# A change to a kernel

A Trainium2 kernel in Tile. Each change is traced through the code before it is run; then its result is given, and at the end why.

## The inputs

From the reference program:

~~~python
D_MODEL = 1024
BATCH = 1
SEQ = 512
DEPTH = 2
GRID_W = 64
CTX_LEN = 256
N_MOD = 9
FFN_HIDDEN = 2816
NORM_EPS = 1e-6
ROPE_THETA = 10000.0
Q_BLOCK = 128
DIFF_HEADS = 4
DIFF_HD = 64
MLA_HEADS = 4
MLA_Q_RANK = 256
MLA_KV_RANK = 128
MLA_NOPE = 128
MLA_ROPE = 64
MLA_V = 128
MLA_SCALE = (MLA_NOPE + MLA_ROPE) ** -0.5
SSD_HEADS = 16
SSD_HD = 64
SSD_INNER = SSD_HEADS * SSD_HD
SSD_GROUPS = 4
SSD_STATE = 128
SSD_CONV = 5
SSD_CHUNK = 128
NA_HEADS = 8
NA_HD = 64
NA_WIN_R = 8
NA_WIN_C = 16
DIFF_W = DIFF_HEADS * 2 * DIFF_HD
MLA_OUT = MLA_HEADS * MLA_V
AB_SIZES = (DIFF_W, DIFF_W, DIFF_W, MLA_Q_RANK, MLA_KV_RANK, MLA_ROPE)
IN_AB = DIFF_W * 3 + MLA_Q_RANK + MLA_KV_RANK + MLA_ROPE
MIX_AB = DIFF_W + MLA_OUT
SSD_CONV_CH = SSD_INNER + 2 * SSD_GROUPS * SSD_STATE
NA_W = NA_HEADS * NA_HD
CD_SIZES = (SSD_INNER, SSD_CONV_CH, 2 * SSD_HEADS, NA_W, NA_W, NA_W)
IN_CD = SSD_INNER + SSD_CONV_CH + 2 * SSD_HEADS + 3 * NA_W
MIX_CD = SSD_INNER + NA_W
~~~

The reference program's inputs, by name, type and shape:

~~~text
x: float32 [1, 512, 1024]
c: float32 [1, 1024]
ctx: float32 [1, 256, 1024]
c_ctx: float32 [1024]
w_mod: float32 [2, 1024, 9216]
b_mod: float32 [2, 9216]
g_ffn1: float32 [2, 1024]
w_ffn1_in: float32 [2, 1024, 5632]
w_ffn1_out: float32 [2, 2816, 1024]
g_mix: float32 [2, 1024]
g_ffn2: float32 [2, 1024]
w_ffn2_in: float32 [2, 1024, 5632]
w_ffn2_out: float32 [2, 2816, 1024]
ab_w_in: float32 [1, 1024, 1984]
ab_lam_q1: float32 [1, 64]
ab_lam_k1: float32 [1, 64]
ab_lam_q2: float32 [1, 64]
ab_lam_k2: float32 [1, 64]
ab_g_subln: float32 [1, 128]
ab_g_q: float32 [1, 256]
ab_w_uq: float32 [1, 256, 768]
ab_g_kv: float32 [1, 128]
ab_w_ukv: float32 [1, 128, 1024]
ab_w_out: float32 [1, 1024, 1024]
cd_w_in: float32 [1, 1024, 4640]
cd_conv_w: float32 [1, 5, 2048]
cd_conv_b: float32 [1, 2048]
cd_dt_bias: float32 [1, 2, 16]
cd_a_log: float32 [1, 2, 16]
cd_d_skip: float32 [1, 2, 16]
cd_g_norm: float32 [1, 1024]
cd_rpb: float32 [1, 8, 15, 31]
cd_w_out: float32 [1, 1536, 1024]
g_final: float32 [1024]
~~~

## The kernel

This version passes the check below. Parts that the changes do not touch are left out, as marked.

~~~python
import math
from contextlib import ExitStack, nullcontext
import numpy as np
import concourse.bass as bass
import concourse.tile as tile
from concourse import mybir
F32 = mybir.dt.float32
F32R = mybir.dt.float32r
BF16 = mybir.dt.bfloat16
AF = mybir.ActivationFunctionType
ALU = mybir.AluOpType
AX = mybir.AxisListType
P = 128
D = 1024
KD = D // P
NX = 512
NC = 256
T = NX + NC
FF = 2816
NFT = FF // P
EPS = 1e-6
GRID_W = 64
SLOT = 776
NU = 38
STREAMS = ((0, 0, NX), (1, NX, NC))
FINE = ((0, 0, 256), (0, 256, 256), (1, NX, NC))
def fine(streams):
    return FINE if len(streams) == 2 else FINE[:2]
class Acc:
    def __init__(self, parts):
        self.parts = parts
    def at(self, m, c0, n):
        for (p0, ap) in self.parts:
            if p0 <= c0 and c0 + n <= p0 + ap.shape[-1]:
                return ap[:m, c0 - p0:c0 - p0 + n]
        raise AssertionError
    def pieces(self, total):
        out = []
        for (p0, ap) in self.parts:
            n = min(ap.shape[-1], total - p0)
            if n > 0:
                out.append((p0, n, ap[:, :n]))
        return out
MLA_SCALE = 192.0 ** -0.5
LAMBDA_INIT = 0.8 - 0.6 * math.exp(0.0)
ROT = [(i + 16) % 32 for i in range(32)]
CONST_COLS = 128 + 256 + 2 + 128
class Hybrid:
    def __init__(self, es, tc, a):
        self.tc, self.nc, self.a = tc, tc.nc, a
        pool = lambda n, b, **k: es.enter_context(tc.tile_pool(name=n, bufs=b, **k))
# ... lines 52 to 56 left out
        self.psm = pool("sm", 6)
        self.pps = pool("ps", 2, space=bass.MemoryType.PSUM)
        self.ppb = pool("pb", 4, space=bass.MemoryType.PSUM)
        self.pd = pool("dr", 1, space=bass.MemoryType.DRAM)
        self.wmod = {}
        self.wsrcs, self.wq = [], []
        self.held = 0
        self.bg, self.due, self.rate = [], 0.0, 0.0
    def u(self, n=T, dt=F32, name="u"):
        t = self.pu.tile([P, SLOT], dt, tag="u", name=name)
        return t[:, :n]
    def sm(self, n, name, bufs=None, dt=F32):
        k = {} if bufs is None else {"bufs": bufs}
        return self.psm.tile([P, n], dt, tag=f"sm_{name}", name=name, **k)
    def ps(self, name="ps"):
        return self.pps.tile([P, 1024], F32, tag="ps", name=name)
    def pb(self, name="pb"):
        return self.ppb.tile([P, 512], F32, tag="pb", name=name)
    def wraw(self, src):
        n = src.shape[-1]
        r = self.pwr.tile([P, 1024], F32, tag="wr", name="wraw")[:, :n]
        if self.held:
            self.held -= 1
            with self.tc.issue_after(self.gate.ins):
                self.nc.sync.dma_start(r, src)
        else:
            self.nc.sync.dma_start(r, src)
        return r
    def wload(self, src, pool=False):
        nc = self.nc
        n = src.shape[-1]
        r = self.wraw(src)
        H = self.pwh.tile([P, 1024], F32R, tag="wH", name="wH")[:, :n]
        L = self.pwh.tile([P, 1024], F32R, tag="wL", name="wL")[:, :n]
        nc.scalar.copy(H, r)
        (nc.gpsimd if pool else nc.vector).tensor_tensor(L, r, H.bitcast(F32), ALU.subtract)
        return H, L
    def wfeed(self, srcs):
        self.wsrcs.extend(srcs)
    def wahead(self, n):
        while len(self.wq) < n and self.wsrcs:
            self.wq.append(self.wload(self.wsrcs.pop(0)))
    def wtake(self, n):
        self.wahead(n)
        out, self.wq = self.wq[:n], self.wq[n:]
        return out
    def mm3(self, out, l, r, start, stop):
        mm = self.nc.tensor.matmul
        mm(out, l[0], r[0], start=start, stop=False)
        mm(out, l[0], r[1], start=False, stop=False)
        mm(out, l[1], r[0], start=False, stop=stop)
    def acc2(self, name):
        return Acc([(0, self.ps(name))])
    def acc2b(self, name):
        return Acc([(0, self.pb(name)), (NX, self.pb(name))])
    def accs(self, n, name):
        return [self.acc2(name) if i < 2 else self.acc2b(name) for i in range(n)]
    def proj_k(self, blocks, streams, rhs, nk, ready):
        for k in range(nk):
            next(ready)
            for acc, (WH, WL), w0, wk, m in blocks:
                lo = w0 + wk * k
                for (s, c0, n) in streams:
                    self.mm3(acc.at(m, c0, n), (WH[:, lo:lo + m], WL[:, lo:lo + m]),
                             (rhs[0][k][:, c0:c0 + n], rhs[1][k][:, c0:c0 + n]), k == 0, k == nk - 1)
    def proj(self, blocks, streams, rhs, nk, ks=None):
        for (s, c0, n) in streams:
            for k in ks or range(nk):
                for acc, (WH, WL), w0, wk, m in blocks:
                    lo = w0 + wk * k
                    self.mm3(acc.at(m, c0, n), (WH[:, lo:lo + m], WL[:, lo:lo + m]),
                             (rhs[0][k][:, c0:c0 + n], rhs[1][k][:, c0:c0 + n]), k == 0, k == nk - 1)
    def split(self, src, H, L, pool=False):
        nc = self.nc
        nc.scalar.copy(H, src)
        (nc.gpsimd if pool else nc.vector).tensor_tensor(L, src, H.bitcast(F32), ALU.subtract)
    def evac_split(self, src, H, L, scale=None):
        nc = self.nc
        if scale is None:
            nc.scalar.copy(H, src)
            nc.vector.tensor_tensor(L, src, H.bitcast(F32), ALU.subtract)
        else:
            nc.scalar.activation(H, src, AF.Identity, scale=scale)
            nc.vector.scalar_tensor_tensor(L, src, scale, H.bitcast(F32), ALU.mult, ALU.subtract)
    def tick(self, n):
        self.due += n
        while self.due >= 1 and self.bg:
            self.due -= 1
            self.bg.pop(0)()
        self.due = min(self.due, 1.0)
    def pipeline(self, items):
        active = []
        def step():
            for g in list(reversed(active)):
                try:
                    next(g)
                except StopIteration:
                    active.remove(g)
        for it in items:
            if callable(it):
                it()
            else:
                active.append(it)
                step()
        while active:
            step()
    def load(self):
        nc, a = self.nc, self.a
        c = self.pc
        self.cst = c.tile([P, CONST_COLS], F32, name="cst")
        nc.scalar.dma_start(self.cst, a["consts"])
        self.ident = self.cst[:, 0:128]
        self.tri2 = self.cst[:, 128:384]
        self.sel = self.cst[:, 384:386]
        self.ones = self.cst[:, 386:514]
        self.x = c.tile([P, KD, T], F32, name="x")
        self.bmod = c.tile([P, 2, 9, KD], F32, name="bmod")
        nc.scalar.dma_start(self.bmod, a["bmod"])
        self.gcol = c.tile([P, 7, KD], F32, name="gcol")
        nc.scalar.dma_start(self.gcol, a["gcol"])
        self.neghalf = c.tile([P, 8], F32, name="neghalf")
        nc.gpsimd.memset(self.neghalf, -0.5)
        self.mod = [c.tile([P, 9, KD, 2], F32, name=f"mod{l}") for l in range(2)]
        self.gsc = c.tile([P, 6, KD, 2], F32, name="gsc")
        self.half = c.tile([P, 4, KD, 2], F32, name="half")
    def load_small(self):
        nc, a, c = self.nc, self.a, self.pc
        self.absmall = c.tile([P, 8], F32, name="absmall")
        nc.scalar.dma_start(self.absmall, a["absmall"])
        self.convw = c.tile([P, 16, 6], F32, name="convw")
        nc.scalar.dma_start(self.convw, a["convw"])
        self.rows = c.tile([P, 3, 32], F32, name="rows")
        nc.scalar.dma_start(self.rows, a["cdrows"].unsqueeze(0).to_broadcast((P, 3, 32)))
    def load_x(self):
        for k in range(KD):
            self.nc.sync.dma_start(self.x[:, k], self.a["xT"][:, k])
    def silu_c(self):
        nc, a = self.nc, self.a
        cc = self.sm(KD * 2, "ccol", 1)
        nc.scalar.dma_start(cc, a["ccol"])
        self.sc = self.pc.tile([P, KD, 32], F32, name="sc")
        nc.gpsimd.memset(self.sc, 0.0)
        nc.scalar.activation(self.sc[:, :, 0:2], cc.rearrange("p (k s) -> p k s", s=2), AF.Silu)
    def silu_rows(self):
        nc, a = self.nc, self.a
        self.cb = []
        for s in range(2):
            row = []
            for h in range(2):
                t = self.u(512, name="cb")
                nc.scalar.dma_start(t, a["crow"][s:s + 1, h * 512:(h + 1) * 512].to_broadcast((P, 512)))
                nc.scalar.activation(t, t, AF.Silu)
                row.append(t)
            self.cb.append(row)
    def mod_load(self, dt):
        self.wmod[dt] = []
        for k0, nk in ((0, 3), (3, 3), (6, 2)):
            r = self.u(nk * 256, name="wmod")
            self.gate = self.nc.sync.dma_start(r, self.a["wmodA"][dt][:, k0 * 256:(k0 + nk) * 256])
            self.wmod[dt].append((k0, nk, r))
    def mod_first(self, dt):
        nc = self.nc
        acc = self.pb("modacc")
        for k0, nk, r in self.wmod.pop(dt):
# ... lines 221 to 232 left out
    def gscale(self, l, which, dt=None):
        sl = slice(0, KD) if dt is None else slice(dt, dt + 1)
        n = sl.stop - sl.start
        gi = which * 2 + l
        ns = 1 if l == 1 and which == 2 else 2
        self.nc.vector.scalar_tensor_tensor(
            self.gsc[:, gi, sl, :ns], self.mod[l][:, 3 * which + 1, sl, :ns], 1.0,
            self.gcol[:, gi, sl].unsqueeze(2).to_broadcast([P, n, ns]), ALU.add, ALU.mult)
    def half_scale(self, l, which):
        i = l * 2 + which
        ns = 1 if l == 1 and which == 1 else 2
        self.nc.vector.tensor_scalar(self.half[:, i, :, :ns], self.mod[l][:, 2 + 6 * which, :, :ns], 0.5, None, ALU.mult)
# ... lines 245 to 248 left out
        acc = self.sm(4, "modp", 4)
# ... lines 250 to 257 left out
    def queue_mods(self, l, js):
        self.silu_rows()
        both = lambda j: l == 0 or j < 5
        for j in js:
            for dt in range(KD):
                self.bg.append(lambda l=l, j=j, dt=dt: self.mod_block(l, j, dt, (0, 1) if both(j) else (0,)))
            if j % 3 == 1:
                self.bg.append(lambda l=l, j=j: self.gscale(l, j // 3))
            elif j in (2, 8):
                self.bg.append(lambda l=l, j=j: self.half_scale(l, j // 6))
    def rstd(self, srcs, c0, n, count, eps):
        nc = self.nc
        nt = n // P
        ss = self.pb("ss")
        last = len(srcs) - 1
        for i, src in enumerate(srcs):
            for t in range(nt):
                nc.tensor.matmul(ss[:, 2 * t:2 * t + 2], src[:, c0 + t * P:c0 + (t + 1) * P], self.ones[:, 0:2],
                                 start=i == 0 and (t == 0 or last == 0), stop=i == last and (t == nt - 1 or last == 0))
        v = self.sm(8, "v")[:, :nt]
        nc.vector.tensor_scalar(v, ss[:, 0:2 * nt].rearrange("p (t two) -> p t two", two=2)[:, :, 0],
                                1.0 / count, eps, ALU.mult, ALU.add)
        r = self.sm(8, "r")[:, :nt]
        nc.gpsimd.tensor_tensor(r, v, self.neghalf[:, :nt], ALU.pow)
        return r
    def spread(self, r, n):
        bc = self.pb("bc") if n <= 512 else self.ps("bc")
        for t in range(n // P):
            self.nc.tensor.matmul(bc[:, t * P:(t + 1) * P], r[:, t:t + 1].to_broadcast([P, P]), self.ident, start=True, stop=True)
        return bc[:, :n]
    def norm_begin(self):
        self.acc = self.u(T, name="acc")
        self.sql = self.u(T, name="sql")
    def norm_add(self, k, c0, n):
        nc = self.nc
        x, sl = self.x[:, k, c0:c0 + n], slice(c0, c0 + n)
        if k == 0:
            nc.scalar.activation(self.acc[:, sl], x, AF.Square)
        elif k == KD - 1:
            nc.scalar.activation(self.sql[:, sl], x, AF.Square)
        else:
            sq = self.u(n, name="sq")
            nc.scalar.activation(sq, x, AF.Square)
            nc.vector.tensor_tensor(self.acc[:, sl], self.acc[:, sl], sq, ALU.add)
    def norm_next(self, l, which, streams):
        self.nrm = (l, which, fine(streams))
        self.hH = self.hL = None
        self.stats = {}
    def norm_stat(self, ci):
        s, c0, n = self.nrm[2][ci]
        self.stats[ci] = self.rstd((self.acc, self.sql), c0, n, D, EPS)
    def norm_apply(self, ci):
        nc = self.nc
        l, which, chunks = self.nrm
        s, c0, n = chunks[ci]
        bc = self.spread(self.stats.pop(ci), n)
# ... lines 314 to 323 left out
        ts = {}
        def scaled(k):
            ts[k] = self.u(n, name="nt")
            nc.vector.scalar_tensor_tensor(ts[k], self.x[:, k, c0:c0 + n], self.gsc[:, gidx, k, s:s + 1], bc, ALU.mult, ALU.mult)
        for k in range(2):
            scaled(k)
        for k in range(KD):
            t, shift = ts.pop(k), self.mod[l][:, shift_j, k, s:s + 1]
            H, L = self.hH[k][:, c0:c0 + n], self.hL[k][:, c0:c0 + n]
# ... lines 333 to 336 left out
    def head(self, blocks):
        chunks = self.nrm[2]
        h = (self.hH, self.hL)
        last = len(chunks) - 1
        for ci, ch in enumerate(chunks):
            if ci < last:
                self.proj(blocks, [ch], h, KD)
                if ci == 0:
                    self.norm_apply(last)
            else:
                self.proj(blocks, [ch], h, KD, range(0, 4))
                for b in blocks:
                    self.proj([b], [ch], h, KD, range(4, KD))
    def norm_first(self):
# ... lines 351 to 354 left out
        bc = self.spread(self.rstd((self.acc,), 0, T, D, EPS), T)
        def scaled(k):
            t = self.u(T, name="nt")
            for (s, c0, n) in STREAMS:
                self.mark = nc.vector.scalar_tensor_tensor(t[:, c0:c0 + n], self.x[:, k, c0:c0 + n], self.gsc[:, 0, k, s:s + 1],
                                                           bc[:, c0:c0 + n], ALU.mult, ALU.mult)
            return t
        def ready():
# ... lines 363 to 366 left out
            for k in range(KD):
# ... lines 368 to 376 left out
                for (s, c0, n) in STREAMS:
                    H = self.hH[k][:, c0:c0 + n]
# ... lines 379 to 382 left out
    def resid(self, acc, d, ch, scal, norm):
        s, c0, n = ch
        xs = self.x[:, d, c0:c0 + n]
        self.nc.vector.scalar_tensor_tensor(xs, acc.at(P, c0, n), scal[:, d, s:s + 1], xs, ALU.mult, ALU.add)
        if norm and n == 256 and d >= KD - 3:
            self.norm_add(d, c0, n)
    def out_proj(self, nk, rhs, streams, scal, norm):
        if norm:
            self.norm_begin()
        ntail = 3 if norm else 0
        tot = sum(st[2] for st in streams)
        for d in range(KD - ntail):
            w = self.wtake(1)[0]
            self.wahead(1)
            acc = self.acc2("po")
            for st in streams:
                self.proj([(acc, w, 0, P, P)], [st], rhs, nk)
                self.resid(acc, d, st, scal, False)
            self.tick(self.rate)
            if norm:
                self.norm_add(d, 0, tot)
        if norm:
            self.norm_next(*norm)
            self.tick(1000)
            tail = range(KD - ntail, KD)
            w = self.wtake(ntail)
            accs = self.accs(ntail, "po")
            chunks = fine(streams)
            for ci, ch in enumerate(chunks):
                for i, d in enumerate(tail):
                    if ci and i == ntail - 1:
                        self.norm_stat(ci - 1)
                    self.proj([(accs[i], w[i], 0, P, P)], [ch], rhs, nk)
                    self.resid(accs[i], d, ch, scal, True)
                if ci:
                    self.norm_apply(ci - 1)
            self.wahead(1)
            self.norm_stat(len(chunks) - 1)
    def ffn_feed(self, l, which):
        win, wout = self.a[f"win{l}{which}"], self.a[f"wout{l}{which}"]
        f0 = 0
        for nf in (8, 7, 7):
            self.wfeed([win[2 * f0 + j] for j in range(2 * nf)])
            self.wfeed([wout[d][:, f0 * P:(f0 + nf) * P] for d in range(KD)])
            f0 += nf
    def ffn(self, l, which, streams, rate, norm, feed, ready=None):
# ... lines 429 to 432 left out
        for gi, nf in enumerate((8, 7, 7)):
# ... lines 434 to 437 left out
            while i < len(order):
# ... lines 439 to 459 left out
                for acc, (f, half) in zip(accs, take):
# ... lines 461 to 464 left out
                    else:
# ... lines 466 to 468 left out
                        H, L = self.u(n, F32R, "gH"), self.u(n, F32R, "gL")
# ... lines 470 to 476 left out
            f0 += nf
    def rope(self, acc, dst, scale):
        nc = self.nc
        for (c0, n, ap) in acc.pieces(T):
            nc.scalar.activation(dst[:, c0:c0 + n], ap, AF.Copy, scale=scale)
        rot = self.u(NX, name="rot")
        nc.vector.stream_shuffle(rot, dst[:, :NX], mask=ROT)
        nc.vector.tensor_tensor(rot, rot, self.rsin, ALU.mult)
        nc.vector.tensor_tensor(dst[:, :NX], dst[:, :NX], self.rcos, ALU.mult)
        nc.vector.tensor_tensor(dst[:, :NX], dst[:, :NX], rot, ALU.add)
    def rope_split(self, src, scale, name, put):
        f = self.u(T, name="ropef")
        self.rope(src, f, scale)
        yield
        H, L = self.u(T, F32R, name + "H"), self.u(T, F32R, name + "L")
        self.split(f, H, L)
        put((H, L))
    def softmax_parts(self, ps, cols):
        nc = self.nc
        nm = self.sm(1, "nm")
        nc.vector.tensor_reduce(nm, ps[:, :cols], op=ALU.max, axis=AX.X, negate=True)
        p = self.u(cols, name="p")
        s = self.sm(1, "psum")
        nc.scalar.activation(p, ps[:, :cols], AF.Exp, bias=nm, scale=1.0, accum_out=s)
        r = self.sm(1, "rsum")
        nc.vector.reciprocal(r, s)
        return p, r, s
    def transposes(self, src, n, out):
        for t in range(n):
            self.nc.tensor.transpose(out[:, t * P:(t + 1) * P], src[:, t * P:(t + 1) * P], self.ident)
    def head_values(self, vp, t, out):
        nc = self.nc
        for hd in range(4):
            src = vp[:, hd * P:(hd + 1) * P]
            if (hd + t) % 2:
                nc.vector.tensor_copy(out[hd][:, t], src)
            else:
                nc.scalar.copy(out[hd][:, t], src)
    def key_chunks(self, qt):
        return ((0, NX), (NX, NC)) if qt < 4 else ((NX, NC),)
    def mixer_ab(self):
# ... lines 518 to 521 left out
        self.rcos = rt
        rt = self.u(NX, name="rsin")
        nc.sync.dma_start(rt, a["rope"][:, 1])
        self.rsin = rt
        small = self.absmall
        lamv = self.u(256, name="lam")
        nc.scalar.dma_start(lamv, a["lam"].to_broadcast((P, 256)))
# ... lines 529 to 535 left out
        nlam = self.pc.tile([P, 1], F32, name="nlam")
        nc.vector.scalar_tensor_tensor(nlam, le[:, 1:2], LAMBDA_INIT, le[:, 0:1], ALU.subtract, ALU.subtract)
        def block(i):
            w = self.wload(a["wabqk"][i])
            p = self.acc2("pq")
            self.proj([(p, w, 0, P, P)], STREAMS, h, KD)
            return p
        qk = {}
        def head_block(hd, which, acc=None):
            put = lambda v: qk.__setitem__((hd, which), v)
            acc = block(2 * hd + which) if acc is None else acc
            yield from self.rope_split(acc, 1.0 if which else 0.125, "qk"[which], put)
        cat = [None] * 8
        nc.vector.tensor_scalar(small[:, 4:5], small[:, 0:1], 1.0 - LAMBDA_INIT, None, ALU.mult)
        def to_cat(o, gcol, idx):
            pt = self.ps("pt")
            self.transposes(o, 6, pt)
            H, L = self.u(T, F32R, "catH"), self.u(T, F32R, "catL")
            self.evac_split(pt[:, :T], H, L, gcol)
            cat[idx] = (H, L)
        def turned(p, n):
            at = self.u(n * P, name="at")
            for t0 in range(0, n, 4):
                m = min(4, n - t0)
                pt = self.pb("pt")
                self.transposes(p[:, t0 * P:], m, pt)
                nc.scalar.copy(at[:, t0 * P:(t0 + m) * P], pt[:, :m * P])
            return at
        def pv(at, kts, v, hd):
            po = self.pb("po")
            for i, kt in enumerate(kts):
                nc.tensor.matmul(po[:, :P], at[:, i * P:(i + 1) * P], v[hd][:, kt],
                                 start=i == 0, stop=i == len(kts) - 1)
            return po[:, :P]
        ods, sss = {}, {}
        def diff(hd, qt):
            if qt == 0:
                ods[hd] = self.u(T, name="od")
                sss[hd] = self.sm(8, "dss", 2)
            o, ss = ods[hd], sss[hd]
            q, k = qk[(hd, 0)], qk[(hd, 1)]
            kts = range(6) if qt < 4 else range(4, 6)
            n = len(kts)
            off = kts[0] * P
            qs = slice(qt * P, (qt + 1) * P)
            pr = []
            for c in range(2):
                sc = self.ps("sc")
                rows = slice(64 * c, 64 * c + 64)
                for (c0, w) in self.key_chunks(qt):
                    self.mm3(sc[:, c0 - off:c0 - off + w], (q[0][rows, qs], q[1][rows, qs]),
                             (k[0][rows, c0:c0 + w], k[1][rows, c0:c0 + w]), True, True)
                pr.append(self.softmax_parts(sc, n * P))
            (p0, r0, s0), (p1, r1, _) = pr
            rho = self.sm(1, "rho")
            nc.vector.scalar_tensor_tensor(rho, s0, nlam, r1, ALU.mult, ALU.mult)
            nc.vector.scalar_tensor_tensor(p0, p1, rho, p0, ALU.mult, ALU.add)
            yield
            at = turned(p0, n)
            yield
            po = pv(at, kts, vd, hd)
            nc.vector.tensor_scalar(o[:, qs], po, r0, None, ALU.mult)
            sq = self.sm(P, "sqj", 2)
            nc.scalar.activation(sq, o[:, qs], AF.Square, accum_out=ss[:, qt:qt + 1])
            if qt == 5:
                yield
                v = self.sm(8, "v")[:, :6]
                nc.vector.tensor_scalar(v, ss[:, :6], 1.0 / P, EPS, ALU.mult, ALU.add)
                r = self.sm(8, "r")[:, :6]
                nc.gpsimd.tensor_tensor(r, v, self.neghalf[:, :6], ALU.pow)
                o3 = o.rearrange("p (t e) -> p t e", e=P)
                nc.vector.tensor_tensor(o3, o3, r.unsqueeze(2).to_broadcast([P, 6, P]), ALU.mult)
                yield
                to_cat(o, small[:, 4:5], hd)
        lat = {}
        def mla(hd, qt):
            if qt == 0:
                ods[4 + hd] = self.u(T, name="om")
            o = ods[4 + hd]
            rows = slice(64 * (hd % 2), 64 * (hd % 2) + 64)
            qn, kn, qr, kr = lat["qn"][hd], lat["kn"][hd], lat["qr"][hd // 2], lat["kr"]
            kts = range(6) if qt < 4 else range(4, 6)
            n = len(kts)
            off = kts[0] * P
            qs = slice(qt * P, (qt + 1) * P)
            sc = self.ps("sc")
            for (c0, w) in self.key_chunks(qt):
                out = sc[:, c0 - off:c0 - off + w]
                self.mm3(out, (qn[0][:, qs], qn[1][:, qs]), (kn[0][:, c0:c0 + w], kn[1][:, c0:c0 + w]), True, False)
                self.mm3(out, (qr[0][rows, qs], qr[1][rows, qs]), (kr[0][rows, c0:c0 + w], kr[1][rows, c0:c0 + w]), False, True)
            p, r, _ = self.softmax_parts(sc, n * P)
            yield
            at = turned(p, n)
            yield
            po = pv(at, kts, lat["v"], hd)
            nc.vector.tensor_scalar(o[:, qs], po, r, None, ALU.mult)
            if qt == 5:
                yield
                to_cat(o, None, 4 + hd)
        half_w = lambda half: lambda d: a["wabo"][d][:, half * 512:(half + 1) * 512]
        half_rhs = lambda half: ([c[0] for c in cat[4 * half:4 * half + 4]], [c[1] for c in cat[4 * half:4 * half + 4]])
        lat_calls = self.latent(block, small, lat)
        accs = self.accs(3, "pq")
        self.head([(acc, w, 0, P, P) for acc, w in zip(accs, self.wtake(3))])
        items = [head_block(i // 2, i % 2, acc) for i, acc in enumerate(accs)] + [head_block(1, 1)]
        vd = [self.u(T, name="vh").rearrange("p (t e) -> p t e", e=P) for _ in range(4)]
        def values():
            vp = [self.ps("vp") for _ in range(2)]
            vb = [vp[0][:, 0:512], vp[0][:, 512:1024], vp[1][:, 0:512], vp[1][:, 512:1024], self.pb("vp"), self.pb("vp")]
            for kp in range(4):
                w = self.wload(a["wabv"][kp])
                for kk in range(2):
                    k = 2 * kp + kk
                    for t in range(6):
                        self.mm3(vb[t],
                                 (h[0][k][:, t * P:(t + 1) * P], h[1][k][:, t * P:(t + 1) * P]),
                                 (w[0][:, kk * 512:(kk + 1) * 512], w[1][:, kk * 512:(kk + 1) * 512]),
                                 k == 0, k == KD - 1)
            for t in range(6):
                self.head_values(vb[t], t, vd)
            yield
        items.append(values())
        extra = {(0, 1): head_block(2, 0), (0, 4): head_block(2, 1), (1, 1): head_block(3, 0), (1, 4): head_block(3, 1)}
        extra = {k: [v] for k, v in extra.items()}
        spots = [(2, 0), (2, 1), (2, 2), (2, 3), (2, 4), (2, 5), (3, 0), (3, 1), (3, 2), (3, 3), (3, 4)]
        for sp, c in zip(spots, lat_calls, strict=True):
            extra[sp] = c
        for hd in range(4):
            for qt in range(6):
                items.append(diff(hd, qt))
                if (hd, qt) in extra:
                    items.extend(extra[(hd, qt)])
        for hd in range(4):
            for qt in range(6):
                items.append(mla(hd, qt))
        self.pipeline(items)
        self.wfeed([half_w(i)(d) for i in range(2) for d in range(KD)])
        self.ffn_feed(0, 1)
        self.out_proj(4, half_rhs(0), STREAMS, self.mod[0][:, 5], None)
        self.out_proj(4, half_rhs(1), STREAMS, self.mod[0][:, 5], (0, 2, STREAMS))
    def latent(self, block, small, lat):
        nc, a = self.nc, self.a
        raw = []
        def project(i):
            p = block(8 + i)
            if i == 3:
                yield from self.rope_split(p, 1.0, "kr", lambda v: lat.__setitem__("kr", v))
            else:
                f = self.u(T, name="lat")
                nc.scalar.copy(f, p.at(P, 0, T))
                raw.append(f)
        def normed(fs, count, gs, key):
            acc = self.u(T, name="lacc")
            nc.scalar.activation(acc, fs[0], AF.Square)
            for f in fs[1:]:
                sq = self.u(T, name="lsq")
                nc.scalar.activation(sq, f, AF.Square)
                nc.vector.tensor_tensor(acc, acc, sq, ALU.add)
            yield
            r = self.rstd((acc,), 0, T, count, EPS)
            yield
            yield
            bc = self.spread(r, T)
            for f, g in zip(fs, gs):
                nc.vector.scalar_tensor_tensor(f, f, g, bc, ALU.mult, ALU.mult)
            yield
            lat[key] = ([], [])
            for f, g in zip(fs, gs):
                H, L = self.u(T, F32R, "latH"), self.u(T, F32R, "latL")
                self.split(f, H, L)
                lat[key][0].append(H)
                lat[key][1].append(L)
        def queries(b):
            if b % 3 == 0:
                lat["wq"] = self.wload(a["wuq"][b // 3])
            p = self.acc2("puq")
            self.proj([(p, lat["wq"], (b % 3) * 256, P, P)], STREAMS, lat["cq"], 2)
            if b < 4:
                H, L = self.u(T, F32R, "qnH"), self.u(T, F32R, "qnL")
                self.evac_split(p.at(P, 0, T), H, L, MLA_SCALE)
                lat.setdefault("qn", []).append((H, L))
                yield
            else:
                yield from self.rope_split(p, MLA_SCALE, "qr", lambda v: lat.setdefault("qr", []).append(v))
        def keys(hd):
            if hd == 0:
                lat["w"] = self.wload(a["wukv"])
                lat["kn"] = []
            p = self.acc2("pkn")
            self.proj([(p, lat["w"], hd * P, P, P)], STREAMS, lat["ckv"], 1)
            H, L = self.u(T, F32R, "knH"), self.u(T, F32R, "knL")
            self.evac_split(p.at(P, 0, T), H, L)
            lat["kn"].append((H, L))
            yield
        def values(j):
            ckv, w = lat["ckv"], lat["w"]
            if j == 0:
                lat["v"] = [self.u(T, name="vh").rearrange("p (t e) -> p t e", e=P) for _ in range(4)]
            for t in range(2 * j, 2 * j + 2):
                vp = self.pb("pvm")
                ts = slice(t * P, (t + 1) * P)
                self.mm3(vp, (ckv[0][0][:, ts], ckv[1][0][:, ts]), (w[0][:, 512:1024], w[1][:, 512:1024]), True, True)
                self.head_values(vp, t, lat["v"])
            yield
        cqn = lambda: normed(raw[:2], 256, (small[:, 1:2], small[:, 2:3]), "cq")
        ckvn = lambda: normed(raw[2:3], 128, (small[:, 3:4],), "ckv")
        late = lambda fn: (yield from fn())
        return [[project(0)], [project(1)], [late(cqn)], [project(2)], [late(ckvn), project(3)], [],
                [queries(b) for b in (0, 1)], [queries(2), queries(3)], [queries(4), queries(5), keys(0), values(0)],
                [keys(1), values(1)], [keys(2), values(2), keys(3)]]
    def mixer_cd(self):
        nc, a = self.nc, self.a
        h = (self.hH, self.hL)
        convw, rows = self.convw, self.rows
        nc.vector.tensor_scalar(convw, convw, 0.5, None, ALU.mult)
        dsum = self.pc.tile([P, 16], F32, name="dsum")
        nc.vector.tensor_tensor(dsum, rows[:, 2, 0:16], rows[:, 2, 16:32], ALU.add)
        yspill = self.pd.tile([KD, P, NX], F32, name="yspill")
        vspill = self.pd.tile([T, 512], F32, name="vspill")
        csd = self.pd.tile([4, 2, 16, P], F32, name="csd")
        def conv(acc_, bi, n, name):
            xp = self.u(SLOT, name="xp")
            nc.gpsimd.memset(xp[:, 0:2], 0.0)
            nc.gpsimd.memset(xp[:, 514:516], 0.0)
            nc.scalar.copy(xp[:, 2:514], acc_.at(P, 0, NX))
            if n > NX:
                nc.gpsimd.memset(xp[:, 772:774], 0.0)
# ... lines 763 to 772 left out
        def tcol(t):
            return t * P if t < 4 else 514 + (t - 4) * P
        def tok_transposes(y, name):
            o = self.u(T, name=name)
            for t0, n in ((0, 4), (4, 2)):
                pt = self.pb("ptt")
                for t in range(n):
                    nc.tensor.transpose(pt[:, t * P:(t + 1) * P], y[:, tcol(t0 + t):tcol(t0 + t) + P], self.ident)
                nc.scalar.copy(o[:, t0 * P:(t0 + n) * P], pt[:, :n * P])
            return o
        grp = [{"x": [None, None]} for _ in range(4)]
        def xbc_done(g, kind, p):
            y = conv(p, {"b": 8 + g, "x0": 2 * g, "x1": 2 * g + 1, "c": 12 + g}[kind], NX if kind == "c" else T, kind)
            if kind == "c":
                grp[g]["cT"] = y
                return
            yield
            yield
            o = tok_transposes(y, "tok")
            if kind == "b":
                grp[g]["bT"], grp[g]["b"] = y, o
            else:
                grp[g]["x"][int(kind[1])] = o
        def xbc(g, kind):
            bi = {"b": 8 + g, "x0": 2 * g, "x1": 2 * g + 1, "c": 12 + g}[kind]
            w = self.wload(a["wxbc"][bi])
            p = self.acc2("pxbc")
            self.proj([(p, w, 0, P, P)], STREAMS[:1] if kind == "c" else STREAMS, h, KD)
            yield from xbc_done(g, kind, p)
        def xbc_first(kinds):
            accs = self.accs(3, "pxbc")
            self.head([(acc, w, 0, P, P) for acc, w in zip(accs, self.wtake(3))])
            return [xbc_done(0, kind, acc) for kind, acc in zip(kinds, accs)]
# ... lines 806 to 825 left out
        tt = self.pc.tile([P, 192], F32, name="dtv")
        dtt = self.pc.tile([P, 192], F32, name="dtt")
        cs = self.pc.tile([P, 2, 6, 16], F32, name="cs")
        ecs = self.pc.tile([P, 2, 6, 16], F32, name="ecs")
        etot = self.pc.tile([P, 2, 6, 16], F32, name="etot")
        wst = self.pc.tile([P, 2, 6, 16], F32, name="wst")
        ldt = self.pc.tile([P, 192], F32, name="ldt")
# ... lines 833 to 900 left out
        def states(g):
# ... lines 902 to 914 left out
            for i in range(5):
                for dr in range(2):
# ... lines 917 to 921 left out
                    if i == 0:
                        S = self.u(256, name="S")
                        nc.scalar.copy(S, pst[:, :256])
                    else:
                        S = xcols[4 * dr + ((i - 1) if dr == 0 else (4 - i))]
# ... lines 927 to 931 left out
        gs = {}
        def chunk(g, t):
# ... lines 934 to 940 left out
            E = self.pe.tile([P, 1024], F32, tag="E", name="E")
# ... lines 942 to 1045 left out
        def na_split(i):
            f = nqk.pop(i)
            n = T if i % 2 else NX
            H, L = self.u(n, F32R, "nH"), self.u(n, F32R, "nL")
            self.split(f, H, L)
            nsp[i] = (H, L)
            if i % 2:
                hp = i // 2
                nsp[("b", hp)] = [self.u(T, name="rpb") for _ in range(2)]
                for e_ in range(2):
                    nc.sync.dma_start(nsp[("b", hp)][e_], a["rpb"][2 * hp + e_])
            yield
# ... lines 1058 to 1060 left out
        def na_unit(hp, gq):
# ... lines 1062 to 1110 left out
            H, L = self.u(NX, F32R, "oH"), self.u(NX, F32R, "oL")
# ... lines 1112 to 1116 left out
        items = xbc_first(("b", "x0", "x1")) + [steps(), xbc(0, "c"), gate(0), xbc(1, "b"), xbc(1, "x0")]
# ... lines 1118 to 1138 left out
        for b in range(KD):
            f = self.u(NX, name="yld")
            nc.sync.dma_start(f, yspill[b])
            H, L = self.u(NX, F32R, "yH"), self.u(NX, F32R, "yL")
# ... lines 1143 to 1172 left out
def _consts():
    c = np.zeros((P, CONST_COLS), np.float32)
    c[:, 0:128] = np.eye(P)
    i = np.arange(P)
    c[:, 128:256] = i[:, None] <= i[None, :]
    c[:, 256:384] = i[:, None] >= i[None, :]
    for g in range(4):
        for s in range(2):
            c[32 * g + s, 384 + s] = 1.0
    c[:, 386:514] = 1.0
    return c
def _rope():
    t = np.arange(NX)
    row = (t // GRID_W).astype(np.float32)
    col = (t % GRID_W).astype(np.float32)
    nf = 16
    freqs = (np.float32(10000.0) ** (-np.arange(nf, dtype=np.float32) / np.float32(nf))).astype(np.float32)
    ar, ac = row[:, None] * freqs, col[:, None] * freqs
    ang = np.concatenate([ar, ar, ac, ac], axis=-1).astype(np.float32)
    cos, sin = np.cos(ang), np.sin(ang)
    sign = np.where((np.arange(64) % 32) < 16, -1.0, 1.0).astype(np.float32)
    tab = np.stack([cos.T, (sin * sign).T], axis=1)
    return np.ascontiguousarray(np.concatenate([tab, tab], axis=0).astype(np.float32))
# ... lines 1196 to 1199 left out
    key = np.arange(256)
    kb, kr, kc8 = key // 64, (key // 8) % 8, key % 8
# ... lines 1202 to 1206 left out
        lo = np.clip(qcol - 8, 0, GRID_W - 16)
# ... lines 1208 to 1212 left out
def _layout(i):
# ... lines 1214 to 1227 left out
    o["wmodA"] = f(wm[0][:, :2048].reshape(KD, P, 2, KD, P).transpose(3, 1, 0, 2, 4).reshape(KD, P, 2048))
    o["wmodT0"] = f(wm[0].T[2048:].reshape(7, KD, P, D))
    o["wmodT1"] = f(wm[1].T.reshape(9, KD, P, D))
    for l in range(2):
        for which, nm in enumerate(("ffn1", "ffn2")):
            wi, wo = i[f"w_{nm}_in"][l], i[f"w_{nm}_out"][l]
            o[f"win{l}{which}"] = f(wi.reshape(KD, P, 2, NFT, P).transpose(3, 2, 1, 0, 4).reshape(2 * NFT, P, D))
            o[f"wout{l}{which}"] = f(wo.reshape(NFT, P, KD, P).transpose(2, 1, 0, 3).reshape(KD, P, FF))
    colblk = lambda w: f(w.reshape(KD, P, -1, P).transpose(2, 1, 0, 3).reshape(-1, P, D))
    pairblk = lambda w: f(w.reshape(4, 2, P, 512).transpose(0, 2, 1, 3).reshape(4, P, D))
    ab = i["ab_w_in"][0]
    o["wabv"] = pairblk(ab[:, 1024:1536])
    qk = ab[:, :1024].reshape(D, 2, 4, P).transpose(0, 2, 1, 3).reshape(D, 1024)
    kr = ab[:, 1920:1984]
    o["wabqk"] = colblk(np.concatenate([qk, ab[:, 1536:1920], kr, kr], 1))
    uq = i["ab_w_uq"][0].reshape(256, 4, 192)
    uqp = np.concatenate([uq[:, :, :128].reshape(256, 512), uq[:, :, 128:].reshape(256, 256)], 1)
    o["wuq"] = f(uqp.reshape(2, P, 2, 3, P).transpose(2, 1, 3, 0, 4).reshape(2, P, 768))
    ukv = i["ab_w_ukv"][0].reshape(P, 4, 2, P)
    o["wukv"] = f(ukv.transpose(0, 2, 1, 3).reshape(P, D))
    o["wabo"] = f(i["ab_w_out"][0].reshape(8, P, KD, P).transpose(2, 1, 0, 3).reshape(KD, P, 1024))
    z1 = np.zeros((P, 4), np.float32)
    o["absmall"] = f(np.concatenate([i["ab_g_subln"][0][:, None], i["ab_g_q"][0].reshape(2, P).T, i["ab_g_kv"][0][:, None], z1], 1))
    o["lam"] = f(np.concatenate([i["ab_lam_q1"][0], i["ab_lam_k1"][0], i["ab_lam_q2"][0], i["ab_lam_k2"][0]])[None])
    cd = i["cd_w_in"][0]
    o["wxbc"] = colblk(cd[:, 1024:3072])
    o["wz"] = f(cd[:, :1024].reshape(2, 4, P, 4, 256).transpose(3, 0, 2, 1, 4).reshape(4, 2, P, 1024))
    o["wdt"] = f(cd[:, 3072:3104].reshape(KD, P, 32).transpose(1, 0, 2).reshape(P, 256))
    nqk = cd[:, 3104:4128].reshape(D, 2, 4, P).transpose(0, 2, 1, 3).reshape(D, 1024)
    o["wnqk"] = colblk(nqk)
    o["wnv"] = f(cd[:, 4128:4640].reshape(2, 4, P, 2, 256).transpose(3, 0, 2, 1, 4).reshape(2, 2, P, 1024))
    cw = np.concatenate([i["cd_conv_w"][0], i["cd_conv_b"][0][None]], 0)
    o["convw"] = f(cw.reshape(6, 16, P).transpose(2, 1, 0))
# ... lines 1261 to 1269 left out
def hybrid_kernel(tc, args, out):
    with ExitStack() as es:
        Hybrid(es, tc, args).run(out)
def kernel(**inputs):
# ... lines 1274 to 1278 left out
    for name, v in arrays.items():
        feed[f"in_{name}"] = v
        args[name] = nc.dram_tensor(f"in_{name}", v.shape, mybir.dt.from_np(v.dtype), kind="ExternalInput").ap()
    out = nc.dram_tensor("out_y", (P, KD, NX), F32, kind="ExternalOutput").ap()
# ... lines 1283 to 1288 left out
~~~

## The check

Each version is built for the chip and then run in the instruction-level simulator with its race detector on. The run must end, and the outputs must be finite and agree with the reference within bounds. A version can fail by a data race, a semaphore race, a deadlock, NaN or inf, wrong values, a read of memory that it has not written, or a refusal by the build. The simulator fills memory that was never written with NaN and refuses most reads of bytes that still belong to an earlier tile. Tile gives a tile its slot at its first write; tiles of one tag take their slots in the order in which the code first writes them, while other ready work may be reordered; a deadlock over slots is found when the kernel is built.

## Change 1, to the kernel above

~~~diff
--- before.py
+++ after.py
@@ -59,6 +59,7 @@
         self.ppb = pool("pb", 4, space=bass.MemoryType.PSUM)
         self.pd = pool("dr", 1, space=bass.MemoryType.DRAM)
         self.wmod = {}
+        self.filler, self.credit, self.share = None, 0.0, 0.0
         self.wsrcs, self.wq = [], []
         self.held = 0
         self.bg, self.due, self.rate = [], 0.0, 0.0
@@ -152,6 +153,7 @@
                     next(g)
                 except StopIteration:
                     active.remove(g)
+                self.fill_some()
         for it in items:
             if callable(it):
                 it()
@@ -160,6 +162,16 @@
                 step()
         while active:
             step()
+    def fill_some(self, cost=None):
+        if self.filler is None:
+            return
+        self.credit += self.share if cost is None else cost
+        while self.credit > 0:
+            c = next(self.filler, None)
+            if c is None:
+                self.filler = None
+                return
+            self.credit -= c
     def load(self):
         nc, a = self.nc, self.a
         c = self.pc
@@ -536,7 +548,8 @@
         nlam = self.pc.tile([P, 1], F32, name="nlam")
         nc.vector.scalar_tensor_tensor(nlam, le[:, 1:2], LAMBDA_INIT, le[:, 0:1], ALU.subtract, ALU.subtract)
         def block(i):
-            w = self.wload(a["wabqk"][i])
+            w = self.wtake(1)[0]
+            self.wahead(1)
             p = self.acc2("pq")
             self.proj([(p, w, 0, P, P)], STREAMS, h, KD)
             return p
@@ -548,10 +561,11 @@
         cat = [None] * 8
         nc.vector.tensor_scalar(small[:, 4:5], small[:, 0:1], 1.0 - LAMBDA_INIT, None, ALU.mult)
         def to_cat(o, gcol, idx):
-            pt = self.ps("pt")
-            self.transposes(o, 6, pt)
             H, L = self.u(T, F32R, "catH"), self.u(T, F32R, "catL")
-            self.evac_split(pt[:, :T], H, L, gcol)
+            for (_, c0, n) in STREAMS:
+                pt = self.pb("pt")
+                self.transposes(o[:, c0:c0 + n], n // P, pt)
+                self.evac_split(pt[:, :n], H[:, c0:c0 + n], L[:, c0:c0 + n], gcol)
             cat[idx] = (H, L)
         def turned(p, n):
             at = self.u(n * P, name="at")
@@ -634,7 +648,8 @@
                 to_cat(o, None, 4 + hd)
         half_w = lambda half: lambda d: a["wabo"][d][:, half * 512:(half + 1) * 512]
         half_rhs = lambda half: ([c[0] for c in cat[4 * half:4 * half + 4]], [c[1] for c in cat[4 * half:4 * half + 4]])
-        lat_calls = self.latent(block, small, lat)
+        self.wfeed([a["wabqk"][3]] + [a["wabv"][i] for i in range(4)] + [a["wabqk"][i] for i in range(4, 12)]
+                   + [a["wuq"][0], a["wuq"][1], a["wukv"]])
         accs = self.accs(3, "pq")
         self.head([(acc, w, 0, P, P) for acc, w in zip(accs, self.wtake(3))])
         items = [head_block(i // 2, i % 2, acc) for i, acc in enumerate(accs)] + [head_block(1, 1)]
@@ -643,7 +658,8 @@
             vp = [self.ps("vp") for _ in range(2)]
             vb = [vp[0][:, 0:512], vp[0][:, 512:1024], vp[1][:, 0:512], vp[1][:, 512:1024], self.pb("vp"), self.pb("vp")]
             for kp in range(4):
-                w = self.wload(a["wabv"][kp])
+                w = self.wtake(1)[0]
+                self.wahead(1)
                 for kk in range(2):
                     k = 2 * kp + kk
                     for t in range(6):
@@ -655,16 +671,13 @@
                 self.head_values(vb[t], t, vd)
             yield
         items.append(values())
-        extra = {(0, 1): head_block(2, 0), (0, 4): head_block(2, 1), (1, 1): head_block(3, 0), (1, 4): head_block(3, 1)}
-        extra = {k: [v] for k, v in extra.items()}
-        spots = [(2, 0), (2, 1), (2, 2), (2, 3), (2, 4), (2, 5), (3, 0), (3, 1), (3, 2), (3, 3), (3, 4)]
-        for sp, c in zip(spots, lat_calls, strict=True):
-            extra[sp] = c
         for hd in range(4):
+            if hd == 0:
+                items.append(lambda: self.start_fill(self.ab_fill(h, qk, small, lat)))
+            items.append(lambda s=(1.3, 1.95, 1.95, 1.7)[hd]: setattr(self, "share", s))
             for qt in range(6):
                 items.append(diff(hd, qt))
-                if (hd, qt) in extra:
-                    items.extend(extra[(hd, qt)])
+        items.append(lambda: self.fill_some(1000.0))
         for hd in range(4):
             for qt in range(6):
                 items.append(mla(hd, qt))
@@ -673,76 +686,115 @@
         self.ffn_feed(0, 1)
         self.out_proj(4, half_rhs(0), STREAMS, self.mod[0][:, 5], None)
         self.out_proj(4, half_rhs(1), STREAMS, self.mod[0][:, 5], (0, 2, STREAMS))
-    def latent(self, block, small, lat):
-        nc, a = self.nc, self.a
+    def start_fill(self, gen):
+        self.filler, self.credit = gen, 0.0
+    def pieces(self, w, w0, wk, nk, rhs, quantum, evac):
+        for (_, c0, n) in STREAMS:
+            acc = self.pb("pf")
+            done = 0.0
+            for k in range(nk):
+                lo = w0 + wk * k
+                self.mm3(acc[:, :n], (w[0][:, lo:lo + P], w[1][:, lo:lo + P]),
+                         (rhs[0][k][:, c0:c0 + n], rhs[1][k][:, c0:c0 + n]), k == 0, k == nk - 1)
+                done += 3 * n / 2400.0
+                if done >= quantum and k < nk - 1:
+                    yield done
+                    done = 0.0
+            evac(c0, n, acc[:, :n])
+            yield done
+    def rope_x(self, dst):
+        nc = self.nc
+        rot = self.u(NX, name="rot")
+        nc.vector.stream_shuffle(rot, dst[:, :NX], mask=ROT)
+        nc.vector.tensor_tensor(rot, rot, self.rsin, ALU.mult)
+        nc.vector.tensor_tensor(dst[:, :NX], dst[:, :NX], self.rcos, ALU.mult)
+        nc.vector.tensor_tensor(dst[:, :NX], dst[:, :NX], rot, ALU.add)
+    def ab_fill(self, h, qk, small, lat):
+        nc = self.nc
+        def take():
+            w = self.wtake(1)[0]
+            self.wahead(1)
+            return w
+        def projected(w, w0, nk, rhs, scale, rope, put, name):
+            f = self.u(T, name="pf")
+            def evac(c0, n, ap):
+                nc.scalar.activation(f[:, c0:c0 + n], ap, AF.Copy, scale=scale)
+                if rope and c0 == 0:
+                    self.rope_x(f)
+            yield from self.pieces(w, w0, P, nk, rhs, 1.2, evac)
+            if name is None:
+                put(f)
+                return
+            H, L = self.u(T, F32R, name + "H"), self.u(T, F32R, name + "L")
+            self.split(f, H, L)
+            put((H, L))
+        for hd in (2, 3):
+            for wh in range(2):
+                yield from projected(take(), 0, KD, h, 1.0 if wh else 0.125, True,
+                                     lambda v, key=(hd, wh): qk.__setitem__(key, v), "qk"[wh])
         raw = []
-        def project(i):
-            p = block(8 + i)
-            if i == 3:
-                yield from self.rope_split(p, 1.0, "kr", lambda v: lat.__setitem__("kr", v))
-            else:
-                f = self.u(T, name="lat")
-                nc.scalar.copy(f, p.at(P, 0, T))
-                raw.append(f)
-        def normed(fs, count, gs, key):
+        for i in range(2):
+            yield from projected(take(), 0, KD, h, 1.0, False, raw.append, None)
+        def squares(fs):
             acc = self.u(T, name="lacc")
             nc.scalar.activation(acc, fs[0], AF.Square)
             for f in fs[1:]:
                 sq = self.u(T, name="lsq")
                 nc.scalar.activation(sq, f, AF.Square)
                 nc.vector.tensor_tensor(acc, acc, sq, ALU.add)
-            yield
-            r = self.rstd((acc,), 0, T, count, EPS)
-            yield
-            yield
-            bc = self.spread(r, T)
-            for f, g in zip(fs, gs):
-                nc.vector.scalar_tensor_tensor(f, f, g, bc, ALU.mult, ALU.mult)
-            yield
+            return acc
+        def scaled(r, fs, gs):
+            for (_, c0, n) in STREAMS:
+                bc = self.spread(r[:, c0 // P:(c0 + n) // P], n)
+                for f, g in zip(fs, gs):
+                    nc.vector.scalar_tensor_tensor(f[:, c0:c0 + n], f[:, c0:c0 + n], g, bc, ALU.mult, ALU.mult)
+        def parts(fs, key):
             lat[key] = ([], [])
-            for f, g in zip(fs, gs):
+            for f in fs:
                 H, L = self.u(T, F32R, "latH"), self.u(T, F32R, "latL")
                 self.split(f, H, L)
                 lat[key][0].append(H)
                 lat[key][1].append(L)
-        def queries(b):
+        acc = squares(raw[:2])
+        yield from projected(take(), 0, KD, h, 1.0, False, raw.append, None)
+        rq = self.rstd((acc,), 0, T, 256, EPS)
+        acc = squares(raw[2:])
+        kr = projected(take(), 0, KD, h, 1.0, True, lambda v: lat.__setitem__("kr", v), "kr")
+        for i in range(2):
+            yield next(kr)
+        scaled(rq, raw[:2], (small[:, 1:2], small[:, 2:3]))
+        for i in range(2):
+            yield next(kr)
+        parts(raw[:2], "cq")
+        rk = self.rstd((acc,), 0, T, P, EPS)
+        yield next(kr)
+        scaled(rk, raw[2:], (small[:, 3:4],))
+        yield from kr
+        parts(raw[2:], "ckv")
+        def evac_to(H, L, scale):
+            return lambda c0, n, ap: self.evac_split(ap, H[:, c0:c0 + n], L[:, c0:c0 + n], scale)
+        lat.update(qn=[], kn=[], qr=[], v=[self.u(T, name="vh").rearrange("p (t e) -> p t e", e=P) for _ in range(4)])
+        for b in range(6):
             if b % 3 == 0:
-                lat["wq"] = self.wload(a["wuq"][b // 3])
-            p = self.acc2("puq")
-            self.proj([(p, lat["wq"], (b % 3) * 256, P, P)], STREAMS, lat["cq"], 2)
+                w = take()
             if b < 4:
                 H, L = self.u(T, F32R, "qnH"), self.u(T, F32R, "qnL")
-                self.evac_split(p.at(P, 0, T), H, L, MLA_SCALE)
-                lat.setdefault("qn", []).append((H, L))
-                yield
+                yield from self.pieces(w, (b % 3) * 256, P, 2, lat["cq"], 1.2, evac_to(H, L, MLA_SCALE))
+                lat["qn"].append((H, L))
             else:
-                yield from self.rope_split(p, MLA_SCALE, "qr", lambda v: lat.setdefault("qr", []).append(v))
-        def keys(hd):
-            if hd == 0:
-                lat["w"] = self.wload(a["wukv"])
-                lat["kn"] = []
-            p = self.acc2("pkn")
-            self.proj([(p, lat["w"], hd * P, P, P)], STREAMS, lat["ckv"], 1)
+                yield from projected(w, (b % 3) * 256, 2, lat["cq"], MLA_SCALE, True, lat["qr"].append, "qr")
+        w = take()
+        ckv = lat["ckv"]
+        for hd in range(4):
             H, L = self.u(T, F32R, "knH"), self.u(T, F32R, "knL")
-            self.evac_split(p.at(P, 0, T), H, L)
+            yield from self.pieces(w, hd * P, P, 1, ckv, 1.2, evac_to(H, L, None))
             lat["kn"].append((H, L))
-            yield
-        def values(j):
-            ckv, w = lat["ckv"], lat["w"]
-            if j == 0:
-                lat["v"] = [self.u(T, name="vh").rearrange("p (t e) -> p t e", e=P) for _ in range(4)]
-            for t in range(2 * j, 2 * j + 2):
+            for t in range(2 * hd, 2 * hd + 2) if hd < 3 else ():
                 vp = self.pb("pvm")
                 ts = slice(t * P, (t + 1) * P)
                 self.mm3(vp, (ckv[0][0][:, ts], ckv[1][0][:, ts]), (w[0][:, 512:1024], w[1][:, 512:1024]), True, True)
                 self.head_values(vp, t, lat["v"])
-            yield
-        cqn = lambda: normed(raw[:2], 256, (small[:, 1:2], small[:, 2:3]), "cq")
-        ckvn = lambda: normed(raw[2:3], 128, (small[:, 3:4],), "ckv")
-        late = lambda fn: (yield from fn())
-        return [[project(0)], [project(1)], [late(cqn)], [project(2)], [late(ckvn), project(3)], [],
-                [queries(b) for b in (0, 1)], [queries(2), queries(3)], [queries(4), queries(5), keys(0), values(0)],
-                [keys(1), values(1)], [keys(2), values(2), keys(3)]]
+                yield 0.65
     def mixer_cd(self):
         nc, a = self.nc, self.a
         h = (self.hH, self.hL)
~~~

### Trace

1. The hunks, in order.
- `__init__`: Python state `filler`, `credit`, `share`.
- `pipeline.step`: `fill_some()` after every advance of an active generator.
- `fill_some`: draws from the filler while `credit > 0`.
- `block`: weights through `wtake`/`wahead` (tags `wr`, `wH`, `wL`).
- `to_cat`: two `pb` tiles instead of one `ps` tile.
- `wfeed` of 16 blocks replaces `lat_calls`.
- `values`: weights through the queue.
- Items: `extra` removed; `start_fill`, shares, final `fill_some(1000.0)`.
- `latent` becomes `pieces`, `rope_x`, `ab_fill`; accumulators on tag `pb` (4 slots), many tiles on tag `u`.

2. Does the queue order match the takes? `wtake(3)` for `head` takes three blocks fed on lines left out. Then `block(3)` takes `wabqk[3]`, `values` takes `wabv[0..3]`, and the filler takes `wabqk[4..7]` (hd 2, 3), `[8]`, `[9]`, `[10]`, `[11]` (kr), `wuq[0]`, `wuq[1]`, `wukv`. That is 1+4+8+3 = 16, the feed order. The queue is empty when `wabo` is fed.

3. Filler yields. For n=512 one k costs 3·512/2400 = 0.64, so yields come at k=1, 3, 5 and after `evac` (1.28 each). For n=256 one k costs 0.32: yields at k=3 (1.28) and after `evac` (1.28). An eight-k projection gives 6 yields, 7.68 in all. `kr` is advanced by 2+2+1 = 5 `next` calls, then `yield from kr` gives the sixth and the split. No early `StopIteration`, and no yield is `None`.

4. Is `qk[(2, ·)]` set when `diff(2, 0)` reads it? `diff` needs 3 advances plus the terminating one is merged: advance 1 scores, 2 `turned`, 3 `pv` and stop; qt=5 has 5. The filler starts before `diff(0,0)`, when `values` is still active for its last advance. Fill calls per step in hd 0: 2, 2, 3, 3, 3, 3 = 16, credit 20.8. In hd 1: 3, 3, 4 (diff(0,5) fourth), 4, 3, 3 = 20, credit 39. Total 59.8 before `diff(2,0)`. The four qk projections cost 30.72, and the last `put` happens on the next draw. The keys exist in time. Hd 2 adds 39, giving 98.8. The whole filler costs 8·7.68 + 6·1.92 + 4·0.96 + 6·0.65 = 61.44+11.52+3.84+3.9 = 80.7. It ends during hd 2, around `diff(2,3)`, far earlier than the old placement's end at (3,4).

5. PSUM groups. `pieces` keeps a group open in its own `pb` tile across yields, `start` at k=0, `stop` at k=nk-1. The Trainium skill, "PSUM — Partial Sum Buffer", states that a `first_mm` clears the bits of the whole bank on the written quadrants; a [128, 512] fp32 tile is one bank, and other live tiles take other banks, so interleaved matmuls leave the group alone. Can `pb` run out while `pf` is open? `turned` allocates `pt` and evacuates it at once, `pv` likewise, `to_cat`, `rstd` and `spread` likewise. At most one `pf` stays open. The later matmuls of `pf` follow a `pt` transpose on TensorE, and that transpose needs one of three other slots, each released by readers earlier in program order. No cycle on `pb`.

6. `rstd((acc,), 0, T, ...)`: nt=6, `last == 0`, each matmul has start and stop, disjoint columns 0:12. `r` is `sm(8,"r")` with 6 bufs; `rq` and `rk` plus `diff`'s one stay under 6. `scaled`: `r[:, 0:4]` with n=512, `r[:, 4:6]` with n=256; `spread` uses `pb`; the product has one PSUM input `bc`. `acc` for ckv is squared from `raw[2]` before `scaled(rk, ...)` overwrites it. Counts 256 and P=128 match the old ones.

7. `projected`: `f[:, 0:512]` is written by the ScalarE copy, `rope_x` touches only `:NX`, `f[:, 512:768]` is written by the second `evac`, and `split` reads all after both. Offsets: `lo = w0 + P·k`, with w0 = (b%3)·256, at most 512+128+128 = 768, the width of `wuq`. `keys` uses hd·128 with nk=1; values use columns 512:1024 for t = 0..5 over hd 0..2. `to_cat`: `o[:, 0:512]` gives 4 transposes, `o[:, 512:768]` gives 2; `evac_split` covers 0:768 of H and L. `scale=None` takes the copy branch. All close.

8. Weight slots. The `pwh` buffer count is left out. The filler holds one weight in use and one prefetched, two per tag; `wtake(3)` followed by `wahead(1)` in `out_proj` asks for at least three. Two fit.

9. Slots of tag `u`. `NU = 38` is the likely count; the pool line is left out. Count the live tiles as the filler runs, a tile living from first write to last use.
Around credit 31 (about `diff(1,1)`/`diff(1,2)`): hH/hL 16, rcos/rsin 2, vd 4, qk of hd 1, 2, 3 12 = 34 (qk0 was last read at `diff(0,5)`, credit about 17 to 21). `ods[0]` turns into `cat[0]` (2) at step (1,3); `ods[1]` 1. That gives 36 to 37. In flight per `diff`: `p0` and `p1` at advance 1, `p0` until `turned`, `at` until `pv`.

10. Run that by hand. At step (1,0) credit starts at 20.8: q2, k2 done at 15.36, q3 done at 23.04. Step (1,0) ends at 26.65, (1,1) at 32.5. So within (1,1) k3 is split: live are at most h 16, rope 2, vd 4, q1 k1 4, q2 k2 4, q3 2, `f` 1, new H, L 2, `ods[0]` 1, `ods[1]` 1 = 37. `step` goes over `reversed(active)`: newest first. In (1,1): `diff(1,1)` writes `p0`, `p1` (credit 28.6), then `diff(1,0)` writes `at` and frees its `p0` (30.55), then `diff(0,5)` advance 3; its fill reaches 32.5. Draws continue while credit is positive: the draw ending at 30.72 comes with credit 30.55, and the split comes after `diff(0,5)`'s `pv`. Live then: `p0` of (1,1), read in the next step, and `at` of (1,0), read in the next step. Total 37+2 = 39 at the write of L, against 38.

11. Can any of the 39 be released by instructions that do not wait behind that write? H is written by ScalarE, L by VectorE, needing `f` and H live. `at` of (1,0) is released by `pv`, later in the code, which needs a `pb` slot; Tile may reorder other ready work, so if `pv` gets one, that frees one slot: 38. Freeing `p0` of (1,1) needs a new `at`, whose first write is behind L in tag order. So the split just fits. Afterwards `f` is released: 37 with H, L and `p0`.

12. Step (1,2). The same fill already began `raw[0]` matmuls; its `f` is first written at `evac`, credit 30.72+5.12 = 35.84. Base: at most h 16, rope 2, vd 4, qk 12, ods 2 = 36. `diff(1,2)` writes `p0`, `p1` while `p0` of (1,1) is live, since its `at` comes later in tag order. Count: 36 + p0(1,1) + p0(1,2) = 38, and `p1` needs slot 39. Releasable without a new `u` write? The transposes of `p0(1,1)` go to `pb`: 4+2 blocks in two `pt` tiles, which fit in the free `pb` slots, and they release `p0(1,1)` without `at`. But `pt` follows in `pb` order only tiles already traced, so this works: `p1` gets the slot. Now 36 + p0 + p1 = 38; `p1` is freed by the combine, `at(1,1)` takes it: 38. Then `raw[0]`'s `f` needs one: `at(1,1)` would be freed by `pv`, or `p0(1,2)` by transposes, if they get a `pb` slot. It lives on: base 37.

13. Step (1,3), credit 40.3 to 48.1. `diff(1,3)` needs `p0` and `p1` together: `p0` is written by Exp, and both are read by the combine. Base 37 + 2 = 39, with `raw[0]` kept until `parts`. Can base shrink? `ods[0]` is released by `to_cat` transposes into two `pb` tiles, traced later in this step behind `pt` tiles of (1,2), which need `at`; `pb` tiles traced before them: `pt`×2 of (1,2), `po`, plus `pf`. Those exhaust the four slots before `to_cat`'s `pt` can be written. Later it only worsens: `cat[0]` 2 replaces `ods[0]`, `raw[1]` adds one: 16+2+4+12+2+1+2 = 39 before qk1 is last read at (1,5). hH/hL are still read by `wabqk[10]`, `[11]`.

14. The count assumes hH/hL are `u` tiles; their allocation is left out, though the printed pools show no other home for them. With them, demand passes 38 during hd 1 and no release is reachable. Indices, banks and queue order close. The forecast is a slot deadlock on tag `u`, found at build.

Verdict before the run: it deadlocks (chance of passing: 17 in 100).

### Result

The version deadlocked.

~~~text
DeadlockException: Deadlock detected!
Tile p_6600 (needed by I-6602, InstActivation from kernel.py::512) is waiting for a slot of tag 'u' of pool 'u' (bufs=38); all of that tag's slots are held by at_6498, hH_5044, hH_5045, hH_5046, hH_5047, hH_5048, hH_5049, hH_5050, hH_5051, hL_5052, hL_5053, hL_5054, hL_5055, hL_5056, hL_5057, hL_5058, hL_5059, kH_5808, kH_6159, kH_6437, kL_5809, kL_6160, kL_6438, od_5812, od_6264, p_6586, pf_6447, qH_5608, qH_5993, qH_6315, qL_5609, qL_5994, qL_6316, rcos_5224, rsin_5226, vh_5507, vh_5508, vh_5509.
Tile po_6645 (needed by I-6646, InstMatmult from kernel.py::581) is waiting for a slot of tag 'pb' of pool 'pb' (bufs=4); all of that tag's slots are held by pf_6564, pf_6632, pt_6622, pt_6628.
Tile sc_6718 (needed by I-6719, InstMatmult from kernel.py::106) is waiting for a slot of tag 'ps' of pool 'ps' (bufs=2); all of that tag's slots are held by sc_6591, sc_6707.
Tile wH_7105 (needed by I-7107, InstTensorCopy from kernel.py::92) is waiting for a slot of tag 'wH' (without tag= or offset=, a tile's tag is its name) of pool 'wh' (bufs=4); all of that tag's slots are held by wH_6559, wH_6675, wH_6807, wH_6997.
Tile wraw_8755 (needed by I-8756, InstDMACopy from kernel.py::84) is waiting for a slot of tag 'wr' of pool 'wr' (bufs=3); all of that tag's slots are held by wraw_7103, wraw_8716, wraw_8722.
If the tiles on a line above must be live at the same time, raise bufs= for their tag or give some of them another tag.
  line 1335, in kernel: with tile.TileContext(nc) as tc:
~~~

## Trying a fix

Step 13: `p_6600` is `p1` of `diff(1, 3)`, refused at 38 of 38. Its base is 36, as `vd[0]` is gone; `at_6498` and `p_6586` complete it. `po_6645` cannot free `at_6498`. Repair: pace the shares, so `raw` waits for qk1's release, and `cq` for hH/hL's.

~~~diff
--- before.py
+++ after.py
@@ -675,5 +675,5 @@
             if hd == 0:
                 items.append(lambda: self.start_fill(self.ab_fill(h, qk, small, lat)))
-            items.append(lambda s=(1.3, 1.95, 1.95, 1.7)[hd]: setattr(self, "share", s))
+            items.append(lambda s=(1.3, 0.55, 0.8, 1.6)[hd]: self.pace(s))
             for qt in range(6):
                 items.append(diff(hd, qt))
@@ -687,4 +687,6 @@
         self.out_proj(4, half_rhs(0), STREAMS, self.mod[0][:, 5], None)
         self.out_proj(4, half_rhs(1), STREAMS, self.mod[0][:, 5], (0, 2, STREAMS))
+    def pace(self, share):
+        self.share = share
     def start_fill(self, gen):
         self.filler, self.credit = gen, 0.0
@@ -766,9 +768,9 @@
         for i in range(2):
             yield next(kr)
-        parts(raw[:2], "cq")
         rk = self.rstd((acc,), 0, T, P, EPS)
         yield next(kr)
         scaled(rk, raw[2:], (small[:, 3:4],))
         yield from kr
+        parts(raw[:2], "cq")
         parts(raw[2:], "ckv")
         def evac_to(H, L, scale):
~~~

Credit now reads 20.8, 31.8, 47.8 and 79.8 after the four heads. The last qk split lands in step (1,5), after the scores release qk1, and the first `raw` tile in hd 2. The base stays at 35 or less while hH/hL live. The risk is exactness: `to_cat` reaches 38 in step (1,3), and the final burst of `kn` tiles reaches 38 beside `p0` and `at`. One miscounted tile would deadlock again. Chance of passing: 72 in 100.

The patched version passed the check.

The run confirms that the paced shares and the later `parts(raw[:2], "cq")` together remove the slot deadlock, and that nothing hidden behind it fails the check; the patched version was not run on a chip. The counts of 35 and 38 are not shown, nor is the need for the `cq` move, which no run tested alone. The patch cures the fault for the check. It gives up the early start of the latent projections within the heads; the filler stays.

## Why change 1 failed

The deciding rule comes from the check and the message: tiles of one tag are first written in code order. A release helps a waiting tile only if it can happen without a write ordered behind that tile; here the `pb` slots that `pv` needs are held by tiles whose evacuation is ordered so. The original kernel was protected by placement: `head_block(3, 1)` at (1, 4), latent projections from (2, 0).

On a chip. The build stops while the instructions are being ordered, so no program exists and nothing reaches a chip.

The trace in hindsight. Step 13 decided it, naming the demand of `diff(1,3)`, but two errors cancelled in its 39.
- Step 5, "No cycle on `pb`": `pv`'s `po` waits on two `pf` and two `pt`, whose evacuations wait on `u`.
- Step 10, "vd 4", "37+2 = 39": `vd[0]` is freed by the `pv` of `diff(0,5)`, and `ods[1]` is first written only in step (1,2), giving 35+2 = 37. Step 9 has the same "vd 4": its 34 is 33, and its "36 to 37" is 35 to 36.
- Step 11, "Freeing `p0` of (1,1) needs a new `at`": the transposes into two `pt` tiles free it, as step 12 itself finds. Its 39, 38 and 37 are each two too high, for the same `vd[0]` and `ods[1]`.
- Step 12, "Base … = 36", "base 37": 34 when `diff(1,2)` writes `p0` and `p1`, as `ods[1]` is first written behind them, and 36, so its sums of 38 and its "slot 39" are two too high, or one if `at` of (1,0) is still live; `p1` of `diff(1,2)` would take the 37th or 38th slot.
- Step 13, "Base 37 + 2": 36 + `at` + 2. "`po`, plus `pf`": `po` gets no slot; a second `pf` holds it. The last sum is 38.

Steps 8, 9 and 14 rested on left-out lines; the message settles `wH` bufs=4, `u` bufs=38, and hH/hL on `u`.

To carry over. When a change interleaves background work earlier into a pipeline that shares one pool tag, run the pacing by hand and count live tiles at the peak, dropping each at its last use, read or write. For each release relied on, check that the slot it needs in another pool is not held by tiles whose readers wait on the full tag.
